# Score, joined-score and stream-state output matmuls of the HGRN2 heads rewritten as two 64-column halves

A Trainium2 kernel in raw Bass, reviewed for correctness before it was run.

## The reference

~~~python
import jax, jax.numpy as jnp
from jax import lax
import numpy as np
D_MODEL = 1024
BATCH = 1
SEQ = 1024
DEPTH = 2
DEC_BATCH = 8
DEC_SEQ = 16
PAST_LEN = 2048
CHUNK = 64
N_MIXERS = 2
N_CONV_LAYERS = (DEPTH + 1) // 2
N_HGRN_LAYERS = DEPTH // 2
CONV_K = 31
HG_HEADS = 8
HG_DK = D_MODEL // HG_HEADS
HG_DV = D_MODEL // HG_HEADS
HG_BLOCK = 16
D_FF = 2816
FFN_K = 3
EPS = 1e-6
kernel_name = 'hybrid_conformer_hgrn2_stream_step'
def rmsnorm(x, g):
    xf = x.astype(jnp.float32)
    y = xf * lax.rsqrt(jnp.mean(xf * xf, axis=-1, keepdims=True) + EPS)
    return (y * g.astype(jnp.float32)).astype(x.dtype)
def layernorm(x, g, b):
    xf = x.astype(jnp.float32)
    mu = jnp.mean(xf, axis=-1, keepdims=True)
    var = jnp.mean(jnp.square(xf - mu), axis=-1, keepdims=True)
    y = (xf - mu) * lax.rsqrt(var + EPS)
    return (y * g.astype(jnp.float32) + b.astype(jnp.float32)).astype(x.dtype)
def causal_dwconv(xp, w, b):
    c = xp.shape[-1]
    y = lax.conv_general_dilated(xp, w[:, None, :].astype(xp.dtype), (1,), 'VALID',
                                 dimension_numbers=('NWC', 'WIO', 'NWC'),
                                 feature_group_count=c)
    return y + b
def conv_module(h, buf, w_pw1, b_pw1, w_dw, b_dw, ln_g, ln_b, w_pw2, b_pw2):
    u = h @ w_pw1 + b_pw1
    a, gt = jnp.split(u, 2, axis=-1)
    glu = a * jax.nn.sigmoid(gt)
    xp = jnp.concatenate([buf.astype(glu.dtype), glu], axis=1)
    new_buf = xp[:, xp.shape[1] - (CONV_K - 1):]
    y = causal_dwconv(xp, w_dw, b_dw)
    y = jax.nn.silu(layernorm(y, ln_g, ln_b))
    return y @ w_pw2 + b_pw2, new_buf
def _to_blocks(a, pad, c):
    bsz, t, _ = a.shape
    a = jnp.pad(a, ((0, 0), (0, pad), (0, 0)))
    a = a.reshape(bsz, (t + pad) // HG_BLOCK, HG_BLOCK, HG_HEADS, c)
    return a.transpose(1, 0, 3, 2, 4)
def hgrn2_mix(h, s0, w_in, lb, norm_w, w_o):
    bsz, t, _ = h.shape
    proj = (h @ w_in).astype(jnp.float32)
    q, fl, iv, g = jnp.split(proj, 4, axis=-1)
    f = lb + (1.0 - lb) * jax.nn.sigmoid(fl)
    log_f = jnp.log(f)
    k = 1.0 - f
    pad = (-t) % HG_BLOCK
    qb = _to_blocks(q, pad, HG_DK)
    kb = _to_blocks(k, pad, HG_DK)
    ib = _to_blocks(iv, pad, HG_DV)
    lfb = _to_blocks(log_f, pad, HG_DK)
    mask = jnp.tril(jnp.ones((HG_BLOCK, HG_BLOCK), dtype=bool))
    def step(s, blk):
        qc, kc, ic, lfc = blk
        bcum = jnp.cumsum(lfc, axis=2)
        diff = bcum[:, :, :, None, :] - bcum[:, :, None, :, :]
        decay = jnp.where(mask[:, :, None], jnp.exp(jnp.minimum(diff, 0.0)), 0.0)
        scores = jnp.einsum('bhtk,bhsk,bhtsk->bhts', qc, kc, decay)
        o = (jnp.einsum('bhts,bhsv->bhtv', scores, ic)
             + jnp.einsum('bhtk,bhkv->bhtv', qc * jnp.exp(bcum), s))
        b_last = bcum[:, :, -1]
        s = (jnp.exp(b_last)[..., None] * s
             + jnp.einsum('bhsk,bhsv->bhkv', kc * jnp.exp(b_last[:, :, None] - bcum), ic))
        return s, o
    s_fin, o = lax.scan(step, s0.astype(jnp.float32), (qb, kb, ib, lfb))
    o = o.transpose(1, 0, 3, 2, 4).reshape(bsz, -1, HG_HEADS, HG_DV)[:, :t]
    o = o * lax.rsqrt(jnp.mean(o * o, axis=-1, keepdims=True) + EPS)
    o = o.reshape(bsz, t, D_MODEL) * norm_w.astype(jnp.float32) * jax.nn.silu(g)
    return o.astype(h.dtype) @ w_o, s_fin.astype(s0.dtype)
def conv_ffn(h, buf, w_up, b_up, w_dw, b_dw, w_down, b_down):
    u = h @ w_up + b_up
    xp = jnp.concatenate([buf.astype(u.dtype), u], axis=1)
    new_buf = xp[:, xp.shape[1] - (FFN_K - 1):]
    c = causal_dwconv(xp, w_dw, b_dw)
    a, v = jnp.split(c, 2, axis=-1)
    return (jax.nn.silu(a) * v) @ w_down + b_down, new_buf
def trunk(x, conv_bufs, hgrn_states, ffn_bufs, P):
    lb_p = jax.nn.softmax(P['hg_lb_logits'].astype(jnp.float32), axis=0)
    lbs = jnp.cumsum(lb_p, axis=0) - lb_p[0]
    conv_new, hgrn_new, ffn_new = [], [], []
    for i in range(DEPTH):
        j = i // N_MIXERS
        h = rmsnorm(x, P['norm_mix_w'][i])
        if i % N_MIXERS == 0:
            out, nb = conv_module(h, conv_bufs[j], P['cv_w_pw1'][j], P['cv_b_pw1'][j],
                                  P['cv_w_dw'][j], P['cv_b_dw'][j], P['cv_ln_g'][j],
                                  P['cv_ln_b'][j], P['cv_w_pw2'][j], P['cv_b_pw2'][j])
            conv_new.append(nb)
        else:
            out, ns = hgrn2_mix(h, hgrn_states[j], P['hg_w_in'][j], lbs[j],
                                P['hg_norm_w'][j], P['hg_w_o'][j])
            hgrn_new.append(ns)
        x = x + out
        h = rmsnorm(x, P['norm_ffn_w'][i])
        out, fb = conv_ffn(h, ffn_bufs[i], P['ff_w_up'][i], P['ff_b_up'][i], P['ff_w_dw'][i],
                           P['ff_b_dw'][i], P['ff_w_down'][i], P['ff_b_down'][i])
        ffn_new.append(fb)
        x = x + out
    y = rmsnorm(x, P['norm_final_w'])
    return y, jnp.stack(conv_new), jnp.stack(hgrn_new), jnp.stack(ffn_new)
def setup_inputs(seed: int = 0) -> dict:
    key = jax.random.key(seed)
    ks = iter(jax.random.split(key, 32))
    def nrm(shape, scale):
        return jax.random.normal(next(ks), shape, jnp.float32) * scale
    D, F = D_MODEL, D_FF
    NC, NH = N_CONV_LAYERS, N_HGRN_LAYERS
    return {
        'x_prompt': nrm((BATCH, SEQ, D), 1.0),
        'x_sample': nrm((DEC_BATCH, DEC_SEQ, D), 1.0),
        'cache_conv': nrm((NC, DEC_BATCH, CONV_K - 1, D), 0.5),
        'state_hgrn': nrm((NH, DEC_BATCH, HG_HEADS, HG_DK, HG_DV), 0.5),
        'cache_ffn': nrm((DEPTH, DEC_BATCH, FFN_K - 1, 2 * F), 1.0),
        'norm_mix_w': 1.0 + nrm((DEPTH, D), 0.02),
        'norm_ffn_w': 1.0 + nrm((DEPTH, D), 0.02),
        'norm_final_w': 1.0 + nrm((D,), 0.02),
        'cv_w_pw1': nrm((NC, D, 2 * D), D ** -0.5),
        'cv_b_pw1': nrm((NC, 2 * D), 0.02),
        'cv_w_dw': nrm((NC, CONV_K, D), CONV_K ** -0.5),
        'cv_b_dw': nrm((NC, D), 0.02),
        'cv_ln_g': 1.0 + nrm((NC, D), 0.02),
        'cv_ln_b': nrm((NC, D), 0.02),
        'cv_w_pw2': nrm((NC, D, D), D ** -0.5),
        'cv_b_pw2': nrm((NC, D), 0.02),
        'hg_w_in': nrm((NH, D, 4 * D), D ** -0.5),
        'hg_lb_logits': nrm((NH, D), 0.5),
        'hg_norm_w': 1.0 + nrm((NH, D), 0.02),
        'hg_w_o': nrm((NH, D, D), D ** -0.5),
        'ff_w_up': nrm((DEPTH, D, 2 * F), D ** -0.5),
        'ff_b_up': nrm((DEPTH, 2 * F), 0.02),
        'ff_w_dw': nrm((DEPTH, FFN_K, 2 * F), FFN_K ** -0.5),
        'ff_b_dw': nrm((DEPTH, 2 * F), 0.02),
        'ff_w_down': nrm((DEPTH, F, D), F ** -0.5),
        'ff_b_down': nrm((DEPTH, D), 0.02),
    }
def reference(x_prompt, x_sample, cache_conv, state_hgrn, cache_ffn,
              norm_mix_w, norm_ffn_w, norm_final_w,
              cv_w_pw1, cv_b_pw1, cv_w_dw, cv_b_dw, cv_ln_g, cv_ln_b, cv_w_pw2, cv_b_pw2,
              hg_w_in, hg_lb_logits, hg_norm_w, hg_w_o,
              ff_w_up, ff_b_up, ff_w_dw, ff_b_dw, ff_w_down, ff_b_down):
    P = dict(norm_mix_w=norm_mix_w, norm_ffn_w=norm_ffn_w, norm_final_w=norm_final_w,
             cv_w_pw1=cv_w_pw1, cv_b_pw1=cv_b_pw1, cv_w_dw=cv_w_dw, cv_b_dw=cv_b_dw,
             cv_ln_g=cv_ln_g, cv_ln_b=cv_ln_b, cv_w_pw2=cv_w_pw2, cv_b_pw2=cv_b_pw2,
             hg_w_in=hg_w_in, hg_lb_logits=hg_lb_logits, hg_norm_w=hg_norm_w, hg_w_o=hg_w_o,
             ff_w_up=ff_w_up, ff_b_up=ff_b_up, ff_w_dw=ff_w_dw, ff_b_dw=ff_b_dw,
             ff_w_down=ff_w_down, ff_b_down=ff_b_down)
    bp = x_prompt.shape[0]
    zero_conv = jnp.zeros((N_CONV_LAYERS, bp, CONV_K - 1, D_MODEL), x_prompt.dtype)
    zero_hgrn = jnp.zeros((N_HGRN_LAYERS, bp, HG_HEADS, HG_DK, HG_DV), jnp.float32)
    zero_ffn = jnp.zeros((DEPTH, bp, FFN_K - 1, 2 * D_FF), x_prompt.dtype)
    y_prompt, conv_p, hgrn_p, ffn_p = trunk(x_prompt, zero_conv, zero_hgrn, zero_ffn, P)
    y_sample, conv_s, hgrn_s, ffn_s = trunk(x_sample, cache_conv, state_hgrn, cache_ffn, P)
    return (y_prompt, y_sample, conv_p, hgrn_p, ffn_p, conv_s, hgrn_s, ffn_s)
_drawn_inputs = setup_inputs
def setup_inputs(seed=0):
    import zlib
    import numpy as np
    out = dict(_drawn_inputs(seed))
    spreads = {}
    factors = {'norm_final_w': 8.2,
     'cv_ln_g': 2.974,
     'cv_ln_b': 3.327,
     'hg_norm_w': 22.359,
     'cv_b_pw2': 2.715,
     'ff_b_dw': 3.55,
     'ff_b_down': 2.781}
    for name, (base, spread) in spreads.items():
        noise = np.random.default_rng([zlib.crc32(name.encode()), seed]).standard_normal(out[name].shape)
        drawn = base * np.exp(spread * noise) if base else spread * noise
        out[name] = __import__('jax').numpy.asarray(drawn.astype(out[name].dtype))
    for name, factor in factors.items():
        out[name] = (out[name] * factor).astype(out[name].dtype)
    return out
~~~

## The kernel before

This version passed the check below.

Parts that the change does not touch are left out, as marked.

~~~python
from contextlib import ExitStack
import concourse.bass as bass
from concourse import mybir
ALU = mybir.AluOpType
ACT = mybir.ActivationFunctionType
F32 = mybir.dt.float32
F32R = mybir.dt.float32r
U8 = mybir.dt.uint8
P = 128
D = 1024
SEQ = 1024
NB, NS = 8, 16
T = SEQ + NB * NS
KD = D // P
CONV_K = 31
HIST = CONV_K - 1
TOEPLITZ = (1, 3, 5, 6, 7)
BLK = 32
WPAD = 3 * BLK
FF = 2816
FT = FF // P
FGROUPS = FT // 2
HEADS = 8
EPS = 1e-6
NCH = 3
COLS = SEQ // BLK + NB
BANK_GROUPS = 12
CW = T // NCH
LAST_PROMPT = SEQ - 2 * CW
TCH = T // P
PCH = SEQ // P
HALF, SUB = T // 2, T // 4
PAIRS = KD // 2
PRODUCTS = 7
RING = 6
RING_AT = (4, 1, 3, 5, 0, 2)
REGION_AT = 224
PLAIN = (0, 1, FGROUPS - 1)
QUADS = (FT - 2 * len(PLAIN)) // 4
COUPLES = QUADS * KD // 4
UP_ROWS = FT + 2 * COUPLES
FFN_UNITS = 2 * len(PLAIN)
FFN_TILES = len(PLAIN) * KD
FFN_STORE = 3 * FT
HG_BIGS = 4 * HEADS
# ... lines 46 to 48 left out
U_HG = U_F0 + FFN_UNITS
U_WO = U_HG + HG_BIGS
U_F1 = U_WO + KD
D_F0 = U_F0
D_HG = D_F0 + FFN_STORE
D_F1 = D_HG + HG_BIGS + KD
UNITS = D_F1 + FFN_STORE
# ... lines 56 to 62 left out
T_HG = T_F0 + FFN_TILES
T_F1 = T_HG + KD
TILES = T_F1 + FFN_TILES
M_N0, M_F0, M_HG = 0, 3, 7
M_F1 = M_HG + 3
M_FIN = M_F1 + 4
Y_POOL = 2
# ... lines 70 to 73 left out
NPAR = 15
FW0, FW1, FW2, FBU, FBD = range(5)
LEVELS = 8
STREAM_LEVELS = 5
JOINED = (2, 4, 6)
A_CHUNKS = 5
WIDE = 6 * P // 4
def pw1_tile(what, c):
    return T_PW1 + PW1.index((what, c))
T_MEAN, T_VAR = pw1_tile("MEAN", 0), pw1_tile("VAR", 0)
BIGS = [("F", 0), ("Q", 0), ("V", 0)]
# ... lines 85 to 93 left out
SMALLS = []
# ... lines 95 to 111 left out
NARROW = ("SUM", "J2B", "J4B", "J6B", "NS")
# ... lines 113 to 133 left out
def build(nc, d_w, d_x, d_par, d_taps, d_ffp, d_fhist, d_chist, d_state, d_const, d_mask,
          o_y, o_convp, o_convs, o_hgp, o_hgs, o_ffn):
    with ExitStack() as ctx:
        def sb(name, shape, dt=F32):
            return ctx.enter_context(nc.sbuf_tensor(name, shape, dt))
        def sem(name):
            return ctx.enter_context(nc.semaphore(name))
        RSTD = sb("RSTD", [P, T])
        PAR = sb("PAR", [P, NPAR, KD])
        CONST = sb("CONST", [P, 2 * P + NB])
        IDENT = CONST[:, 0:P]
        ONES = CONST[:, P:2 * P]
        ROWM = CONST[:, 2 * P:2 * P + NB]
        NEG_MEAN = sb("NEG_MEAN", [P, P])[:]
        SMALL = sb("SMALL", [P, 3 + 2 * KD + TCH])
        EPSC = SMALL[:, 0:1]
        LB = SMALL[:, 1:1 + KD]
        OMLB = SMALL[:, 1 + KD:1 + 2 * KD]
        R9 = SMALL[:, 1 + 2 * KD:1 + 2 * KD + TCH]
        PAD = SMALL[:, 1 + 2 * KD + TCH:2 + 2 * KD + TCH]
        BSUM = SMALL[:, 2 + 2 * KD + TCH:]
        ARENA_F = 17664
        XB_LOW = 6 * 4 * HALF + 2 * HALF
        def over(name, at, shape, dt=F32):
            with ExitStack() as here:
                if at:
                    here.enter_context(nc.sbuf_tensor(name + "_at", [P, at], F32))
                return here.enter_context(nc.sbuf_tensor(name, shape, dt))
        X_AT, XH_AT, W_AT = 0, KD * T, 3 * KD * T
        HGA_AT = W_AT + 6 * 1024
        XB_A = over("XB_A", HGA_AT, [P, XB_LOW], F32R)
        XB_AF = over("XB_AF", HGA_AT, [P, XB_LOW])
        XB_B = over("XB_B", XH_AT, [P, 16 * 2 * HALF], F32R)
        XB_BF = over("XB_BF", XH_AT, [P, 16 * 2 * HALF])
        XB_X = over("XB_X", X_AT, [P, 4 * 2 * HALF], F32R)
        XB_XF = over("XB_XF", X_AT, [P, 4 * 2 * HALF])
        RAW0_AT, TMP_AT, GS_AT, FREE_AT, U_AT = 0, 2048, 3072, 3200, 6656
        WAY_B = over("WAY_B", HGA_AT, [P, 14 * T], F32R)
        WAY_BF = over("WAY_BF", HGA_AT, [P, 14 * T])
        TMP = over("TMP", XH_AT + TMP_AT, [P, 2, PAIRS * P])
        GS = over("GS", XH_AT + GS_AT, [P, NB * NS])
        OPS = over("OPS", W_AT, [P, RING, 1024], F32R)
        RAW = [over("RAW0", XH_AT + RAW0_AT, [P, 2, 1024]), over("RAW1", X_AT + 4 * T, [P, 2, 1024])]
        U = over("U", XH_AT + U_AT, [P, 2, 2 + SEQ + NB * (2 + NS)])
        C = over("C", X_AT + KD * T - 2 * (SEQ + NB * (2 + NS)), [P, 2, SEQ + NB * (2 + NS)])
        GR = over("GR", HGA_AT, [P, 2, T])
        GHL = [over(f"GHL{g}", HGA_AT + a * T, [P, 2, 2, T], F32R) for g, a in enumerate((2, 6, 0))]
        GR_END = over("GR_END", XH_AT, [P, 2, T])
        FDIAG = over("FDIAG", HGA_AT, [P, T])
        PRE_OUT = [over(f"PRE{o}", HGA_AT + (5 + 2 * o) * T, [P, 1024], F32R) for o in range(4)]
        XT_END = over("XT_END", XH_AT, [P, 2 * BLK * COLS])
        WT_END = over("WT_END", XH_AT + KD * T, [P, 4 * BLK * 2 * BLK])
        X = sb("X", [P, KD, T])
        XH = sb("XH", [P, KD, T], F32R)
        XL = sb("XL", [P, KD, T], F32R)
        WRAW = sb("WRAW", [P, 2, 1024])
        WH = sb("WH", [P, 2, 1024], F32R)
        WL = sb("WL", [P, 2, 1024], F32R)
        HGA = sb("HGA", [P, ARENA_F])
# ... lines 193 to 203 left out
        PW, SW = SEQ + BLK, 2 * BLK
        GLUS = [cut(PW + NB * SW, of=HGA) for _ in range(3)]
        WT_FLAT = cut(4 * BLK * SW, of=HGA)
        WT = WT_FLAT.rearrange("p (g t i) -> p g t i", g=BLK, t=2)
        TAPS = cut(CONV_K, KD, of=HGA)
        squares_at = at[0]
        XT = [cut(BLK, COLS, of=HGA) for _ in range(2)]
        XT_LAST = [XT_END[:, t * BLK * COLS:(t + 1) * BLK * COLS].rearrange("p (g b) -> p g b", g=BLK) for t in range(2)]
        WT_LAST = WT_END[:].rearrange("p (g t i) -> p g t i", g=BLK, t=2)
        BT = cut(COLS, BLK, of=HGA)
        STMP = cut(NB, BLK, of=HGA)
        at[0] = squares_at
        CSQ = cut(3, T, of=HGA)
        CACC = WT_FLAT[:, 2 * BLK * SW:2 * BLK * SW + T]
        at[0] = 4 * T
        LSQ = cut(NCH * KD, CW, of=HGA)
        EARLY = KD - 2
        MSUM = GLUS[2][:, 0:T]
        WP = GLUS[2][:, HIST:HIST + KD * WPAD].rearrange("p (c m) -> p c m", c=KD)
        WPD = nc.dram_tensor("taps_padded", [KD, P, WPAD], F32, kind="Internal").ap()
        EXT = 2 + SEQ + NB * (2 + NS)
        CE = EXT - 2
        at[0] = 3 * T
        DIAG = cut(T)
        at[0] = XB_LOW
        FFP = cut(2 * FT, 5)
        NEGB = cut(2 * FT)
        CB = cut(2 * FT)
        at[0] = 2 * (ARENA_F // 2) - 2 * T
        assert XB_LOW + 7 * 2 * FT <= at[0]
        FHIST = HGA[:, at[0]:at[0] + 4 * FT * NB].rearrange("p (a b) -> p a b", a=2 * FT)
        UOUT = HGA[:, at[0] + T:at[0] + T + 2 * FT * (2 + 2 * NB)].rearrange("p (a b) -> p a b", a=2 * FT)
        SQ_IN, ACC_IN = cut(1, T), cut(T)
        at[0] = 10 * T
        SQ = cut(2, T)
        ACC = cut(T)
        at[0] = 0
        QFS = [cut(T, of=HGA) for _ in range(2)]
        KRS = [cut(T, of=HGA) for _ in range(2)]
        FG = cut(T, of=HGA)
        TOT = cut(T, of=HGA)
        GATE = cut(T, of=HGA)
        VF_FLAT = cut(T, of=HGA)
        VF = VF_FLAT.rearrange("p (c t) -> p c t", c=TCH)
        VT = cut(TCH, P, of=HGA)
        KT = cut(TCH, P, of=HGA)
        SC = cut(TCH, P, of=HGA)
        OSQ = cut(TCH, P, of=HGA)
        SIN = cut(NB, P, of=HGA)
        ST = cut(PCH, P, of=HGA)
        VM = cut(NB, P, of=HGA)
        MASK = cut(LEVELS * P // 4, of=HGA).bitcast(U8).rearrange("p (l c) -> p l c", l=LEVELS)
        PRE_RAW = [HGA[:, (2 * a + 1) * T:(2 * a + 1) * T + 1024] for a in range(2)]
        OPKEPT = nc.dram_tensor("ops_kept", [2, PRODUCTS, P, 1024], F32, kind="Internal").ap()
        XKEPT = nc.dram_tensor("x_kept", [KD, P, T], F32, kind="Internal").ap()
        GKEPT = nc.dram_tensor("g_kept", [2, FT, P, T], F32, kind="Internal").ap()
        T1, NT2, NT3, B11, B21, B22, T4 = 3, 2, 4, 0, 1, 5, 6
        IN_X = {(T4, 1): 0, (T1, 2): 1, (B22, 2): 2, (NT2, 2): 3}
        XL_AT = KD * T
        IN_XH = {(NT3, 2): (XL_AT, 1), (T4, 2): (XL_AT + T, 2), (B11, 2): (XL_AT + 2 * T, 3),
# ... lines 264 to 266 left out
        BACK_AT = [RAW0_AT] + [IN_XH[sp][0] for sp in ((B11, 2), (B11, 3), (B21, 2), (B21, 3), (NT2, 3), (T1, 3), (NT3, 2))]
        def regained(m):
            return XB_BF[:, BACK_AT[m]:BACK_AT[m] + T]
        def xb(s, p, f32=False):
            if (s, p) in IN_X:
                at = IN_X[s, p] * T
# ... lines 273 to 301 left out
        PRE_ORDER = (B11, B21, T4, T1, NT3, NT2, B22)
        def tmp(t):
            return TMP[:, t, :].rearrange("p (k c) -> p k c", k=PAIRS)
        REGION = ((0, 6), (4, 4), (0, 6), (2, 2), (0, 6), (2, 2), (0, 6))
        OPENS = (0, 1, 3)
# ... lines 307 to 309 left out
        HIGHS = [(s, p) for p in range(2) for s in (B11, B21, NT2, T1, NT3, B22, T4)]
        HIGHS += [(T1, 2), (NT2, 2), (B22, 2), (NT3, 2), (B11, 2), (T4, 2), (B21, 2), (B11, 3), (T1, 3)]
        HIGHS += [(B21, 3), (NT2, 3), (NT3, 3), (T4, 3), (B22, 3)]
        LOWS = [(s, p) for p in range(2) for s in (B11, B21, NT2, T1, NT3, B22, T4)]
        LOWS += [(T1, 2), (NT2, 2), (NT3, 2), (B22, 2), (B11, 2), (T4, 2), (B21, 2), (B11, 3)]
        LOWS += [(B21, 3), (NT2, 3), (T1, 3), (NT3, 3), (B22, 3), (T4, 3)]
        LAST_LOW = (T4, 3)
        SUMS = [(s, p) for p in range(2) for s in (T1, NT2, NT3, T4)]
# ... lines 318 to 325 left out
        WAY_RING = 10
        WAY_RAW_AT = 6 * T
        WAY_RING_AT = WAY_RAW_AT + 1024
        WAY_SLOT = {(B11, 0): 9, (B21, 0): 13, (B22, 0): 1, (NT3, 0): 14, (T1, 0): 15, (NT2, 0): 0, (T4, 0): 10,
                    (B11, 1): 12, (B21, 1): 11, (B22, 1): 2, (NT3, 1): 3, (T1, 1): 4, (NT2, 1): 5, (T4, 1): 8}
        WAY_GATE = {B11: (0, 0), B21: (1, 0), B22: (1, 1), NT3: (0, 1)}
        WAY_HIGHS = (B11, B21, B22, T1, NT2, NT3, T4)
        WAY_LOWS = (B11, B21, NT2, T1, NT3, B22, T4)
        WAY_SUMS = (T1, NT2, NT3, T4)
        WAY_PREP = (("sum", T1), ("low", B11), ("sum", NT2), ("sum", NT3), ("sum", T4), ("low", B21), ("low", NT2),
                    ("low", T1), ("low", NT3), ("low", B22), ("low", T4))
        def way_x(q, s, p, f32=False):
            if q % 2:
                at = (2 * s + p) * T
# ... lines 340 to 387 left out
        BANKS = ctx.enter_context(nc.psum_tensor("BANKS", [P, 8, 512], F32))
        PS, MB = BANKS[:, 0:2 * NCH, :], BANKS[:, 2 * NCH:8, :]
        SMALL_AT = (NCH * 512, 2 * NCH * 512)
        FLAT = BANKS.rearrange("p b w -> p (b w)")
# ... lines 392 to 403 left out
        SUM_W = 40
        SPREADS = ((7, T - 512, T), (6, P, T - 512), (7, 0, P))
        def spread_in(bank, a, b):
            return BANKS[:, bank, 0:b - a]
        STREAM_SUMS = FLAT[:, SMALL_AT[0] + T:SMALL_AT[0] + T + P]
        def chunk(what, c):
            return small(what)[:, c * P:(c + 1) * P]
        def part_chunks(l, part):
# ... lines 412 to 414 left out
        def wide(h, part):
# ... lines 416 to 418 left out
            return home[:, 0:(TCH - A_CHUNKS) * WIDE]
        def joined_out(l, part, i, n=1):
            at = SMALL_AT[small_place(f"J{l}{part}")] + 2 * P * i
            return FLAT[:, at:at + 2 * P * n]
# ... lines 423 to 508 left out
        def third(k):
            return slice(k * CW, (k + 1) * CW)
        def lin(i, per, c):
            return i * per + c if per else c
# ... lines 513 to 540 left out
        def blocks(eng, c, quarters=range(4)):
            for q in quarters:
                own = slice(q * BLK, (q + 1) * BLK)
                for t in range(2):
                    taps = bass.AP(WPD.tensor, (c * P + q * BLK) * WPAD + (1 - t) * BLK,
                                   [[1, BLK], [WPAD, BLK], [1, BLK]])
                    if c < KD - 1:
                        eng.dma_start(WT[own, :, t, own], taps).then_inc(wt_in, 16)
                    else:
                        eng.dma_start(WT_LAST[own, :, t, own], taps).then_inc(last_in, 16)
        block = ctx.enter_context(nc.Block())
        @block.sync
        def _(sp):
# ... lines 554 to 708 left out
            for m in range(KD):
                u, cols = U_WO + m, slice(m * P, (m + 1) * P)
                sp.wait_ge(w_split, u - 1)
                of_heads = WRAW[:, u % 2, :].rearrange("p (h c) -> p h c", h=HEADS)
# ... lines 713 to 937 left out
        def _(pe):
            def free_slot(n, i=0, per=0):
                if per or n >= 2:
                    pe.wait_ge(ps_free[n % 2], lin(i, per // 2, n // 2))
            def product(n, parts, lows=None, hand_over=False, between=None):
                last = len(parts) - 1
                for k, (wh, wl, xh, xl) in enumerate(parts):
# ... lines 945 to 948 left out
                    for q, (w, x) in enumerate(((wh, xh), (wh, xl), (wl, xh))):
                        for c in range(NCH):
                            ins = nc.tensor.matmul(ps_bank(n, c), w, x[:, third(c)],
                                                   start=(k == 0 and q == 0), stop=(k == last and q == 2),
                                                   skip_group_check=between is not None)
                    if hand_over and k < last:
                        ins.then_inc(x_used, 1)
                return ins
            def big(n, u, i=0, per_n=0, per_u=0, lows=None, hand_over=False, between=None):
                pe.wait_ge(w_split, lin(i, per_u, u + 1))
                if between is not None:
# ... lines 960 to 972 left out
            def ffn(layer, t0, u0, m0, q0, last=None):
                def product_part(i, s, pairs):
                    r = PRODUCTS * (layer * UP_ROWS + i) + s
                    w, out = op(r), region(i, s)
                    for p in pairs:
# ... lines 978 to 980 left out
                        for q, (a, b) in enumerate(((0, 0), (0, 1), (1, 0))):
                            for c in range(2):
                                cols = slice(c * SUB, (c + 1) * SUB)
                                ins = nc.tensor.matmul(out[:, cols], w[:, a, p, :], x[:, b, cols],
                                                       start=s in OPENS and p == 0 and q == 0,
                                                       stop=p == PAIRS - 1 and q == 2, skip_group_check=True)
                    if p == PAIRS - 1:
                        ins.then_inc(up_done, 1)
# ... lines 989 to 1044 left out
                def way_couple(q, n):
                    for s in range(PRODUCTS):
                        for ab in range(2):
# ... lines 1048 to 1063 left out
                            for p in range(2):
# ... lines 1065 to 1067 left out
                                for k, (a, b) in enumerate(((0, 0), (0, 1), (1, 0))):
                                    for c in range(2):
                                        cols = slice(c * SUB, (c + 1) * SUB)
                                        ins = nc.tensor.matmul(out[:, cols], w[:, a, p, :], x[:, b, cols],
                                                               start=s in OPENS and p == 0 and k == 0,
                                                               stop=p == 1 and k == 2, skip_group_check=True)
                            ins.then_inc(up_done, 1)
                pe.wait_ge(read_v, read_no(layer, FT) - 1)
# ... lines 1076 to 1096 left out
            def convolved(c, g0=0, g1=BLK):
# ... lines 1098 to 1106 left out
                for g in range(g0, g1):
# ... lines 1108 to 1111 left out
                    for t in range(2):
                        blocks_of = xt[t][:, g, :].rearrange("p (r b) -> p r b", r=1).broadcast_to([P, times, COLS])
                        ins = nc.tensor.matmul(out, wt[:, g, t, :], blocks_of, start=t == 0, stop=t == 1,
                                               skip_group_check=True)
                if c == KD - 1:
                    if g1 % BANK_GROUPS == 0 or g1 == BLK:
# ... lines 1118 to 1120 left out
            PARTS = (0, 6, 11, 16, 20, 24, 28, 32)
            def with_conv(c):
                return lambda k: convolved(c, PARTS[k], PARTS[k + 1]) if k < KD - 1 else None
            def mean(k, c):
# ... lines 1125 to 1129 left out
                ins = nc.tensor.matmul(ps_bank(T_MEAN, c), NEG_MEAN, (MSUM if k < EARLY else X[:, k, :])[:, third(c)],
                                       start=k < EARLY, stop=k == KD - 1, skip_group_check=True)
                if k == KD - 1:
                    ins.then_inc(mean_full, 1)
            def first_unit():
                wh, wl = [[w[:, 0, k * P:(k + 1) * P] for k in range(KD)] for w in (WH, WL)]
                def row(w, x, k, start=False, stop=False):
                    for c in range(NCH):
                        ins = nc.tensor.matmul(ps_bank(T_PW1, c), w[k], x[:, k, third(c)], start=start, stop=stop)
# ... lines 1139 to 1189 left out
            def variance(c):
                if c == 0:
                    free_slot(T_VAR)
                for p in range(KD // 2):
                    pe.wait_ge(pair_rdy, KD // 2 * c + p + 1)
                    for t in range(NCH):
                        ins = nc.tensor.matmul(ps_bank(T_VAR, c)[:, t * P:(t + 1) * P],
                                               LSQ[:, KD * c + 2 * p, t * P:(t + 1) * P], ONES,
                                               start=p == 0 and t == 0, stop=p == KD // 2 - 1 and t == NCH - 1,
                                               skip_group_check=True)
                ins.then_inc(var_full, 1)
            def spread_norm(c):
# ... lines 1202 to 1220 left out
            def ln_row(j, c, k):
# ... lines 1222 to 1224 left out
                for q, (w, x) in enumerate(((wh, XH), (wh, XL), (wl, XH))):
                    ins = nc.tensor.matmul(ps_bank(T_PW2 + j, c), w, x[:, k, third(c)],
                                           start=(k == 0 and q == 0), stop=(k == KD - 1 and q == 2),
                                           skip_group_check=True)
                return ins
            for c in range(NCH - 1):
# ... lines 1231 to 1240 left out
            def part(what, h, k0, k1, lows=None):
# ... lines 1242 to 1249 left out
                for k in range(k0, k1):
                    if lows is not None:
                        pe.wait_ge(x_lo, lows + k + 1)
                    wh, wl = WH[:, s, k * P:(k + 1) * P], WL[:, s, k * P:(k + 1) * P]
                    for q, (w, x) in enumerate(((wh, XH), (wh, XL), (wl, XH))):
                        for c in range(NCH):
                            if k == 0 and q == 0 and a > 1:
                                if c < NCH - 1:
                                    pe.wait_ge(a_bank, (NCH - 1) * (a - 2) + c + 1)
                                else:
                                    pe.wait_ge(a_free, a)
                            ins = nc.tensor.matmul(big_place(what, h)[:, c, :], w, x[:, k, third(c)],
                                                   start=(k == 0 and q == 0), stop=(k == KD - 1 and q == 2),
                                                   skip_group_check=True)
                if k1 == KD:
                    ins.then_inc(a_full, 1)
            def first_values():
                a = big_no("V", 0)
                s = (U_HG + a) % 2
                pe.wait_ge(w_split, U_HG + a + 1)
                for c in range(NCH):
                    if c < NCH - 1:
                        pe.wait_ge(bank_read, c + 1)
                    else:
                        emptied_big(pe, "F", 0)
                    for k in range(KD):
                        wh, wl = WH[:, s, k * P:(k + 1) * P], WL[:, s, k * P:(k + 1) * P]
                        for q, (w, x) in enumerate(((wh, XH), (wh, XL), (wl, XH))):
                            ins = nc.tensor.matmul(big_place("V", 0)[:, c, :], w, x[:, k, third(c)],
                                                   start=(k == 0 and q == 0), stop=(k == KD - 1 and q == 2))
                ins.then_inc(a_full, 1)
            def take(what, h):
                n = small_rank(what, h)
                if n:
                    pe.wait_ge(s_free[small_place(what)], n)
                elif small_place(what):
                    pe.wait_ge(mb_free, M_HG + 3)
                else:
                    emptied_big(pe, "Q", 0)
            def scores(l, h):
                if l == 0:
                    emptied_big(pe, "Q", h)
                elif h == 0:
                    emptied_big(pe, "V", h)
                pe.wait_ge(kq, h * (LEVELS + 1) + l + 1)
                what = f"L{l}"
                take(what, h)
                for c in range(TCH):
                    a = slice(c * P, (c + 1) * P)
                    ins = nc.tensor.matmul(chunk(what, c), KRS[h % 2][:, a], QFS[h % 2][:, a], start=True, stop=True)
                ins.then_inc(s_full, 1)
            def joined(l, part, h):
                n = 2 * JOINED.index(l) + (part == "B")
                pe.wait_ge(kq, h * (LEVELS + 1) + 3 + n)
                pe.wait_ge(q_wide, 2 * len(JOINED) * h + n + 1)
                take(f"J{l}{part}", h)
                c0, c1 = part_chunks(l, part)
                for c in range(c0, c1):
                    q = wide(h, part)[:, (c - c0) * WIDE:(c - c0 + 1) * WIDE]
                    ins = nc.tensor.matmul(joined_out(l, part, c - c0)[:, 0:WIDE], KRS[h % 2][:, c * P:(c + 1) * P], q,
                                           start=True, stop=True)
                if (l, part) == (JOINED[1], "B"):
                    a = slice(PCH * P, T)
                    ins = nc.tensor.matmul(joined_out(l, part, PCH - c0)[:, 0:P], KRS[h % 2][:, a], QFS[h % 2][:, a],
                                           start=True, stop=True)
                ins.then_inc(s_full, 1)
            def values(h):
                emptied_big(pe, "V", h)
                take("VT", h)
                if h:
                    stream_sums()
                for c in range(TCH):
                    ins = nc.tensor.transpose(chunk("VT", c), VF[:, c, :], IDENT)
                ins.then_inc(s_full, 1)
            def stream_sums():
                nc.tensor.matmul(STREAM_SUMS, ONES, OSQ[:, PCH, :], start=True, stop=True)
            def keys(h):
                pe.wait_ge(kq, (h + 1) * (LEVELS + 1))
                take("KT", h)
                for c in range(TCH):
                    ins = nc.tensor.transpose(chunk("KT", c), KRS[h % 2][:, c * P:(c + 1) * P], IDENT)
                ins.then_inc(s_full, 1)
            def stream_states(h):
                emptied_small(pe, "KT", h)
                pe.wait_ge(vm_rdy, h + 1)
                take("NS", h)
                for b in range(0, NB, 4):
                    rows = slice(b * NS, (b + 4) * NS)
                    ins = nc.tensor.matmul(small("NS")[:, b * P:(b + 4) * P], KT[rows, PCH, :], VM[rows, b:b + 4, :],
                                           start=True, stop=True)
                ins.then_inc(s_full, 1)
            def state_steps(h):
                take("DS", h)
                for c in range(PCH):
                    ins = nc.tensor.matmul(chunk("DS", c), KT[:, c, :], VT[:, c, :], start=True, stop=True)
                ins.then_inc(s_full, 1)
            def outputs(h):
                emptied_small(pe, "DS", h)
                pe.wait_ge(state_in, 16 * (h + 1))
                take("O", h)
                q = QFS[h % 2]
                for c in range(TCH):
                    nc.tensor.matmul(chunk("O", c), VT[:, c, :], SC[:, c, :], start=True, stop=c in (0, PCH))
                    if 0 < c < PCH:
                        nc.tensor.matmul(chunk("O", c), ST[:, c - 1, :], q[:, c * P:(c + 1) * P],
                                         start=False, stop=True)
                for b in range(NB):
                    a = PCH * P + b * NS
                    ins = nc.tensor.matmul(chunk("O", PCH)[:, b * NS:(b + 1) * NS], SIN[:, b, :],
                                           q[:, a:a + NS], start=False, stop=True, skip_group_check=True)
                ins.then_inc(s_full, 1)
            def sums(h):
                pe.wait_ge(osq_rdy, h + 1)
                take("SUM", h)
                if h == HEADS - 1:
                    emptied_small(pe, "O", h)
                    stream_sums()
                squares = OSQ.rearrange("p c t -> p (c t)")
                for a in range(0, SEQ, 512):
                    ins = nc.tensor.matmul(small("SUM")[:, a:a + 512], ONES, squares[:, a:a + 512], start=True, stop=True)
                ins.then_inc(s_full, 1)
            part("F", 0, 0, KD, lows=P_HG)
            part("Q", 0, 0, 5)
            stats(M_HG, Q_HG)
            part("Q", 0, 5, KD)
            first_values()
            scores(0, 0)
            part("G", 0, 0, 4)
            scores(1, 0)
            part("G", 0, 4, KD)
            for h in range(HEADS - 2):
                if h:
                    part("G", h, 0, 2)
                    sums(h - 1)
                    part("G", h, 2, 3)
                    scores(0, h)
                    part("G", h, 3, 5)
                    scores(1, h)
                    part("G", h, 5, KD)
                joined(2, "A", h)
                part("V", h + 1, 0, 1)
                joined(2, "B", h)
                part("V", h + 1, 1, 3)
                values(h)
                part("V", h + 1, 3, 6)
                joined(4, "A", h)
# ... lines 1396 to 1456 left out
            def first_out(k0, k1, highs=True, lows=True):
# ... lines 1458 to 1462 left out
                for k in range(k0, k1):
                    wh, wl = WH[:, s, k * P:(k + 1) * P], WL[:, s, k * P:(k + 1) * P]
                    if highs:
                        pe.wait_ge(x_hi, P_WO + k + 1)
                        for q, w in enumerate((wh, wl)):
                            for c in range(NCH):
                                nc.tensor.matmul(ps_bank(T_HG, c), w, XH[:, k, third(c)], start=(k == 0 and q == 0),
                                                 stop=False, skip_group_check=True)
                    if lows:
                        pe.wait_ge(x_lo, P_WO + k + 1)
                        for c in range(NCH):
                            ins = nc.tensor.matmul(ps_bank(T_HG, c), wh, XL[:, k, third(c)], start=False,
                                                   stop=k == KD - 1, skip_group_check=True)
                if k1 == KD:
                    ins.then_inc(ps_full, 1)
            first_out(0, 3, lows=False)
            keys(h)
            first_out(3, 4, lows=False)
            state_steps(h)
            stream_states(h)
            first_out(4, 6, lows=False)
            outputs(h)
            first_out(0, 1, highs=False)
            sums(h)
            first_out(1, 6, highs=False)
            first_out(6, KD - 1)
            def projected(m, k0, k1):
# ... lines 1490 to 1498 left out
                for k in range(k0, k1):
# ... lines 1500 to 1502 left out
                    for q, (w, x) in enumerate(((wh, XH), (wh, XL), (wl, XH))):
                        for c in range(NCH):
                            ins = nc.tensor.matmul(ps_bank(T_HG + m, c), w, x[:, k, third(c)],
                                                   start=(k == 0 and q == 0), stop=(k == KD - 1 and q == 2),
                                                   skip_group_check=True)
                    if m == KD - 1 and k < KD - 1:
                        ins.then_inc(x_used, 1)
                if k1 == KD:
                    ins.then_inc(ps_full, 1)
            def last_out():
                k, s = KD - 1, U_WO % 2
                wh, wl = WH[:, s, k * P:(k + 1) * P], WL[:, s, k * P:(k + 1) * P]
                for c in range(NCH):
                    pe.wait_ge(x_hi, P_WO + KD + c)
                    for w in (wh, wl):
                        nc.tensor.matmul(ps_bank(T_HG, c), w, XH[:, k, third(c)], start=False, stop=False,
                                         skip_group_check=True)
                    pe.wait_ge(x_lo, P_WO + KD + c)
                    ins = nc.tensor.matmul(ps_bank(T_HG, c), wh, XL[:, k, third(c)], start=False, stop=True,
                                           skip_group_check=True)
                ins.then_inc(ps_full, 1)
            projected(1, 0, KD - 1)
# ... lines 1525 to 1536 left out
            def fin_sum(c):
# ... lines 1538 to 1540 left out
                for squares in (ACC, SQ[:, 1, :]):
                    if squares is not ACC:
                        pe.wait_ge(last_sq, c + 1)
                    for t in range(NCH):
                        a = c * CW + t * P
                        ins = nc.tensor.matmul(MB[:, c % 2, t * P:(t + 1) * P], squares[:, a:a + P], ONES,
                                               start=squares is ACC and t == 0,
                                               stop=squares is not ACC and t == NCH - 1, skip_group_check=True)
                ins.then_inc(fin_sums, 1)
            def fin_over(c, twice):
# ... lines 1551 to 1571 left out
        def _(act):
            A = nc.scalar.activation
# ... lines 1574 to 1611 left out
            def history_out(c):
                act.wait_ge(glu_done, c + 1)
                act.dma_start(o_convs[c], streams(c)[:, :, NS:NS + HIST]).then_inc(cache_out[c % 3], 16)
                act.dma_start(o_convp[:, c, :], GLUS[c % 3][:, SEQ:SEQ + HIST]).then_inc(cache_out[c % 3], 16)
            def first_of_sum():
# ... lines 1617 to 1638 left out
            def new_streams(c):
                act.wait_ge(stmp_rdy, TOEPLITZ.index(c) + 1)
                A(X[:, c, SEQ:T].rearrange("p (b s) -> p b s", b=NB), STMP[:, :, 0:NS], ACT.Copy).then_inc(str_rdy, 1)
            sigmoid(0)
            history_out(0)
# ... lines 1644 to 1713 left out
            def ffn(layer, t0, m0, q0, gain, late):
# ... lines 1715 to 1823 left out
                def tap(i, half):
# ... lines 1825 to 1837 left out
                    ac.inc(A(UOUT[:, at, 2:].rearrange("p (b s) -> p b s", b=NB),
                             U[:, half, 2 + SEQ:].rearrange("p (b s) -> p b s", b=NB)[:, :, NS:NS + 2],
                             ACT.Identity, bias=bias))
                def silu(i):
# ... lines 1842 to 1968 left out
            def load_state(h):
                act.dma_start(SIN, d_state[h]).then_inc(state_in, 16)
            def flat(v):
                return v.rearrange("p c t -> p (c t)")
# ... lines 1973 to 1981 left out
            def stream_root():
                return A(OSQ[:, PCH, :], STREAM_SUMS, ACT.Sqrt, bias=EPSC, scale=1.0 / P)
            def root(h):
                full_small(act, "SUM", h)
# ... lines 1986 to 1992 left out
            def states_out(h):
                emptied_small(act, "DS", h)
                act.dma_start(o_hgp[h], ST[:, PCH - 1, :]).then_inc(state_out, 16)
                emptied_small(act, "NS", h)
                act.dma_start(o_hgs[h], VM).then_inc(state_out, 16)
            def output_of(h):
# ... lines 1999 to 2007 left out
            def widened(l, h):
                n = len(JOINED) * h + JOINED.index(l)
                act.wait_ge(q_rdy, n + 1)
                if n == 0:
# ... lines 2012 to 2015 left out
                for part in "AB":
                    c0, c1 = part_chunks(l, part)
                    q = QFS[h % 2][:, c0 * P:c1 * P].rearrange("p (g w) -> p g w", w=4 * m)[:, :, m:]
                    w = wide(h, part)[:, 0:(c1 - c0) * WIDE].rearrange("p (g w) -> p g w", w=6 * m)[:, :, 0:3 * m]
                    A(w, q, ACT.Copy).then_inc(q_wide, 1)
            load_state(0)
# ... lines 2022 to 2094 left out
        def _(dve):
            V = nc.vector
# ... lines 2097 to 2101 left out
            for b in range(3):
                V.memset(GLUS[b][:, 0:HIST], 0.0)
                V.memset(GLUS[b][:, SEQ + HIST:PW], 0.0)
                dc.inc(V.memset(GLUS[b][:, PW:].rearrange("p (b s) -> p b s", b=NB)[:, :, HIST + NS:SW], 0.0))
            dve.wait_ge(const_in, 32)
            V.tensor_reduce(BSUM, PAR[:, C_BDW, :], mybir.AxisListType.X, ALU.add).then_inc(mg_rdy, 1)
# ... lines 2108 to 2153 left out
            def glu_of(c):
                xc, x_str, glu, g_str = glu_parts(c)
                g_new, s_new, n = glu[:, HIST:HIST + SEQ], g_str[:, :, HIST:HIST + NS], pw1_tile("V", c)
                dve.wait_ge(hist_in[c % 3], 16 * (c // 3 + 1))
                if c == 2:
# ... lines 2159 to 2168 left out
            SUMS = MB.rearrange("p b w -> p (b w)")
# ... lines 2170 to 2398 left out
            def ffn(layer, t0, m0, bias, hand_over):
# ... lines 2400 to 2411 left out
                R_STREAMS = RSTD[:, SEQ:T].rearrange("p (b s) -> p b s", b=NB)
# ... lines 2413 to 2586 left out
            def key(h):
                mine()
                V.tensor_scalar(KRS[h % 2], FG, -1.0, 1.0, ALU.mult, ALU.add).then_inc(kq, 1)
            def totals():
                for l in range(1, LEVELS):
# ... lines 2592 to 2596 left out
            def pick(l, h):
# ... lines 2598 to 2603 left out
                V.copy_predicated(SC[:, 0:n, :], MASK[:, l:l + 1, :].broadcast_to([P, n, P]),
                                  small(what)[:, 0:n * P].rearrange("p (c t) -> p c t", c=n)
                                  ).then_inc(s_free[small_place(what)], 1)
            def own(h):
                full_small(dve, "L0", h)
                emptied_big(dve, "Q", h)
                V.tensor_tensor(QFS[h % 2], QFS[h % 2], FG, ALU.mult).then_inc(kq, 1)
                pick(0, h)
            def raised(l, h):
# ... lines 2613 to 2622 left out
            def widened(l, h):
                m = 1 << (l - 1)
                a, w = tot[l - 1]
                dve.wait_ge(q_rdy, len(JOINED) * h + JOINED.index(l) + 1)
                if l == JOINED[0]:
                    if h == 0:
# ... lines 2629 to 2726 left out
            def stream_states(h):
# ... lines 2728 to 2733 left out
                vm = VM.rearrange("p b v -> p (b v)")
                V.tensor_tensor(vm, vm, small("NS"), ALU.add).then_inc(s_free[small_place("NS")], 1)
            def output_low(k):
                dve.wait_ge(x_hi, P_WO + k + 1)
# ... lines 2738 to 2876 left out
def kernel(x_prompt, x_sample, cache_conv, state_hgrn, cache_ffn,
# ... lines 2878 to 2911 left out
    of = [dict(zip("QFVG", (w_in[k * HEADS + h] for k in range(4))),
               W=w_o[:, :, h, :].transpose(1, 0, 2).reshape(P, 1024)) for h in range(HEADS)]
# ... lines 2914 to 2944 left out
    for name, a in ins.items():
        a = np.ascontiguousarray(a)
        arrays["in_" + name] = a
        args.append(nc.dram_tensor("in_" + name, a.shape, mybir.dt.from_np(a.dtype), kind="ExternalInput").ap())
    outs = {"y": [KD, P, T], "convp": [P, KD, HIST], "convs": [KD, P, NB, HIST], "hgp": [HEADS, P, P],
            "hgs": [HEADS, P, NB, P], "ffn": [2, P, 2 * FT, 2 + 2 * NB]}
    for name, shape in outs.items():
        args.append(nc.dram_tensor("out_" + name, shape, F32, kind="ExternalOutput").ap())
# ... lines 2953 to 2964 left out
~~~

## The change

Within a 128-token chunk, levels 0 to 5 only pair tokens that lie in the same 64-token half. The change therefore computes just the two diagonal 64-by-64 blocks for `scores` and for the stream chunk of the level-4 join, and just the two diagonal 64-by-96 blocks for the joins at 2 and 4. The join at 6, whose group is the whole chunk, keeps its full product. The per-stream state term in `outputs` is split by output partition. Each pair of halves then lands on two different column tiles of the PE array, which can work at the same time.

~~~diff
--- before.py
+++ after.py
@@ -1285,8 +1285,14 @@
                 elif small_place(what):
                     pe.wait_ge(mb_free, M_HG + 3)
                 else:
                     emptied_big(pe, "Q", 0)
+            HALVES = (slice(0, P // 2), slice(P // 2, P))
+            def near_scores(out, h, c):
+                k, q = KRS[h % 2][:, c * P:(c + 1) * P], QFS[h % 2][:, c * P:(c + 1) * P]
+                for own in HALVES:
+                    ins = nc.tensor.matmul(out[own, own], k[:, own], q[:, own], start=True, stop=True)
+                return ins
             def scores(l, h):
                 if l == 0:
                     emptied_big(pe, "Q", h)
                 elif h == 0:
@@ -1294,10 +1300,9 @@
                 pe.wait_ge(kq, h * (LEVELS + 1) + l + 1)
                 what = f"L{l}"
                 take(what, h)
                 for c in range(TCH):
-                    a = slice(c * P, (c + 1) * P)
-                    ins = nc.tensor.matmul(chunk(what, c), KRS[h % 2][:, a], QFS[h % 2][:, a], start=True, stop=True)
+                    ins = near_scores(chunk(what, c), h, c)
                 ins.then_inc(s_full, 1)
             def joined(l, part, h):
                 n = 2 * JOINED.index(l) + (part == "B")
                 pe.wait_ge(kq, h * (LEVELS + 1) + 3 + n)
@@ -1305,14 +1310,16 @@
                 take(f"J{l}{part}", h)
                 c0, c1 = part_chunks(l, part)
                 for c in range(c0, c1):
                     q = wide(h, part)[:, (c - c0) * WIDE:(c - c0 + 1) * WIDE]
-                    ins = nc.tensor.matmul(joined_out(l, part, c - c0)[:, 0:WIDE], KRS[h % 2][:, c * P:(c + 1) * P], q,
-                                           start=True, stop=True)
+                    out, k = joined_out(l, part, c - c0)[:, 0:WIDE], KRS[h % 2][:, c * P:(c + 1) * P]
+                    if l == JOINED[-1]:
+                        ins = nc.tensor.matmul(out, k, q, start=True, stop=True)
+                    else:
+                        for own, of in zip(HALVES, (slice(0, WIDE // 2), slice(WIDE // 2, WIDE))):
+                            ins = nc.tensor.matmul(out[own, of], k[:, own], q[:, of], start=True, stop=True)
                 if (l, part) == (JOINED[1], "B"):
-                    a = slice(PCH * P, T)
-                    ins = nc.tensor.matmul(joined_out(l, part, PCH - c0)[:, 0:P], KRS[h % 2][:, a], QFS[h % 2][:, a],
-                                           start=True, stop=True)
+                    ins = near_scores(joined_out(l, part, PCH - c0)[:, 0:P], h, PCH)
                 ins.then_inc(s_full, 1)
             def values(h):
                 emptied_big(pe, "V", h)
                 take("VT", h)
@@ -1354,10 +1361,11 @@
                         nc.tensor.matmul(chunk("O", c), ST[:, c - 1, :], q[:, c * P:(c + 1) * P],
                                          start=False, stop=True)
                 for b in range(NB):
                     a = PCH * P + b * NS
-                    ins = nc.tensor.matmul(chunk("O", PCH)[:, b * NS:(b + 1) * NS], SIN[:, b, :],
-                                           q[:, a:a + NS], start=False, stop=True, skip_group_check=True)
+                    for own in HALVES:
+                        ins = nc.tensor.matmul(chunk("O", PCH)[own, b * NS:(b + 1) * NS], SIN[:, b, own],
+                                               q[:, a:a + NS], start=False, stop=True, skip_group_check=True)
                 ins.then_inc(s_full, 1)
             def sums(h):
                 pe.wait_ge(osq_rdy, h + 1)
                 take("SUM", h)
~~~

## The check

The check is the build for the chip, then a run in the instruction-level simulator with its race detector on. The run must end, and the outputs must be finite and agree with the reference within bounds. The ways it can end:

A. it passes
B. a data race: two accesses to the same memory (SBUF, PSUM or DRAM) that nothing orders, a PSUM bank conflict among them
C. a semaphore race: a wait that different increments can meet, or an increment or clear that is not ordered with a wait and can change what the wait sees
D. deadlock or hang: instructions wait on each other for ever, whether the build finds the cycle, the simulator stops, or the run times out
E. NaN or inf turns up in an output or on the way
F. wrong values: finite, but they differ from the reference by more than the check allows
G. a read of memory that was never written or still holds another tile's data, or an access out of bounds
H. the build refuses the kernel: no space, an operand or instruction that the hardware rules do not allow, or a check of the builder such as low-precision accumulation
I. the chip stops the program with an error

## The review, before the run

**Unwritten score blocks (least trusted).** Each 128×128 score chunk now leaves two 64×64 blocks untouched, and each halved join leaves two 64×96 blocks. `pick` still reads the whole region: `V.copy_predicated(SC[:, 0:n, :], MASK..., small(what)[:, 0:n * P]...)`. The question is whether a selected element can fall in a stale block.
- Level l pairs tokens inside a group of 2^l, with `m = 1 << (l - 1)`. L0 and L1 need groups of 1 and 2.
- The join at 2 works in groups of 4m = 8, and the join at 4 in groups of 32. Both divide 64.
- The join at 6 has 4m = 128 and crosses the halves. `if l == JOINED[-1]` keeps it whole.
- Stream chunks hold 16-token sequences, so they stay inside a half.

A selected element is therefore always freshly written. The stale ones are only predicated away.

**Never-written PSUM.** Some stale words might never have been written before head 0. One candidate is the last columns of bank 3, because `ps_bank` products fill 384 of 512 columns and Toeplitz groups fill 480. Such words would be NaN in the simulator. A predicated copy leaves `SC` alone there, so the NaN would not reach a matmul. Danger remains only if a hidden joined pick does arithmetic on the full block, or if the simulator rejects the read itself. The joined pick is not shown. Its selection depends on the partition s, so it has to be masked in some way.

**Wide layout.** `widened` maps each 4m columns of q to 6m columns, contiguous by group.
- m = 2 gives 16 groups of 12 columns, which is 192.
- m = 8 gives 4 groups of 48, which is 192.
- Half of `WIDE` is 96, which is 8 or 2 whole groups and exactly 64 tokens.

So `out[own, of]`, `k[:, own]` and `q[:, of]` agree.

**Tile position.** The operands start at partition 0 with K = 128 and M = 64. The outputs start at PSUM partition 0 or 64. By the Trainium skill's TensorE page, the output's start partition selects the column tile, and 64 is a legal start. The operands visible here are F32 cuts of `HGA`, not F32R. N is 16, 64 or 96, and no output crosses a bank. `stream_states` already uses 64-row tiles with one increment on its last matmul.

**Concurrent writes to one bank.** The Trainium skill's PSUM page allows different column tiles to write disjoint partitions of one bank at the same time. The two halves own different quadrants, so there is no collision between them.

**Written bits.** Each score half is a complete group, `start=True, stop=True`. Clearing bits for quadrants 2 and 3 disturbs no open sum. In `outputs`, the full `VT`×`SC` matmul for chunk `PCH` sets the bits on all 128 partitions of its columns. Both halves then add with `start=False`. Chunk `PCH` begins at column 1024 of its place, so no other chunk of `O` shares the third bank with it, and no later start clears it before the loop over b. Rows `own` of the result equal `SIN[:, b, own].T @ q`, so the split is exact.

**Semaphores.** `near_scores` returns its second matmul. `scores`, `joined` and `outputs` each still issue one `then_inc(s_full, 1)` on the last instruction. The waits on `kq`, `q_wide`, `state_in` and `s_free` are unchanged, so all counts hold over eight heads. Matmuls finish in program order, so one increment covers both tiles.

**Reuse in flight.** `take` still precedes every first write of a place. `SIN`, `KRS`, `QFS` and the wide buffers are read before the same final increment. The stale words that DVE reads were last written by earlier PE matmuls, which that increment also orders.

**Python scope.** `own`, `of`, `k` and `out` are local names. `HALVES` is bound before the calls that use it.

**Numerics.** Every selected element keeps the same K = 128 contraction in fp32.

A 82%, B 2%, C 1%, D 1%, E 4%, F 3%, G 3%, H 4%, I 0%.

Forecast: A.

## The result

The version read memory that it had not written, or went out of bounds.

~~~text
RuntimeError: Attempt to read data for psum tensor BANKS (id: 1) accessed memory that's partially uninitialized
~~~

## The repair

A later version passed the same check. Against the failing version:

~~~diff
--- before.py
+++ after.py
@@ -1281,44 +1281,44 @@
             def take(what, h):
                 n = small_rank(what, h)
                 if n:
                     pe.wait_ge(s_free[small_place(what)], n)
                 elif small_place(what):
                     pe.wait_ge(mb_free, M_HG + 3)
                 else:
                     emptied_big(pe, "Q", 0)
             HALVES = (slice(0, P // 2), slice(P // 2, P))
-            def near_scores(out, h, c):
+            def near_scores(out, h, c, halves=HALVES):
                 k, q = KRS[h % 2][:, c * P:(c + 1) * P], QFS[h % 2][:, c * P:(c + 1) * P]
-                for own in HALVES:
+                for own in halves:
                     ins = nc.tensor.matmul(out[own, own], k[:, own], q[:, own], start=True, stop=True)
                 return ins
             def scores(l, h):
                 if l == 0:
                     emptied_big(pe, "Q", h)
                 elif h == 0:
                     emptied_big(pe, "V", h)
                 pe.wait_ge(kq, h * (LEVELS + 1) + l + 1)
                 what = f"L{l}"
                 take(what, h)
                 for c in range(TCH):
-                    ins = near_scores(chunk(what, c), h, c)
+                    ins = near_scores(chunk(what, c), h, c, HALVES if l or h else (slice(0, P),))
                 ins.then_inc(s_full, 1)
             def joined(l, part, h):
                 n = 2 * JOINED.index(l) + (part == "B")
                 pe.wait_ge(kq, h * (LEVELS + 1) + 3 + n)
                 pe.wait_ge(q_wide, 2 * len(JOINED) * h + n + 1)
                 take(f"J{l}{part}", h)
                 c0, c1 = part_chunks(l, part)
                 for c in range(c0, c1):
                     q = wide(h, part)[:, (c - c0) * WIDE:(c - c0 + 1) * WIDE]
                     out, k = joined_out(l, part, c - c0)[:, 0:WIDE], KRS[h % 2][:, c * P:(c + 1) * P]
-                    if l == JOINED[-1]:
+                    if l == JOINED[-1] or (h == 0 and l == JOINED[0]):
                         ins = nc.tensor.matmul(out, k, q, start=True, stop=True)
                     else:
                         for own, of in zip(HALVES, (slice(0, WIDE // 2), slice(WIDE // 2, WIDE))):
                             ins = nc.tensor.matmul(out[own, of], k[:, own], q[:, of], start=True, stop=True)
                 if (l, part) == (JOINED[1], "B"):
                     ins = near_scores(joined_out(l, part, PCH - c0)[:, 0:P], h, PCH)
                 ins.then_inc(s_full, 1)
             def values(h):
                 emptied_big(pe, "V", h)
~~~

## Which parts matter

Each of these was run through the same check:

- only the part of the repair at lines 1290 to 1292 (from `def near_scores(out, h, c):`) of the failing version: read memory that it had not written, or went out of bounds, as before
- only the part of the repair at lines 1315 to 1315 (from `if l == JOINED[-1]:`) of the failing version: read memory that it had not written, or went out of bounds, as before
- the repair without its part at lines 1304 to 1304 (from `ins = near_scores(chunk(what, c), h, c)`) of the failing version: read memory that it had not written, or went out of bounds, as before
- the repair without its part at lines 1315 to 1315 (from `if l == JOINED[-1]:`) of the failing version: passed the check

## Why

**The fault.** The change to `scores` replaced one 128×128 product per chunk by `out[own, own]` for two halves. Each chunk then receives two 64×64 diagonal blocks. Rows 0–63 × columns 64–127 and rows 64–127 × columns 0–63 get no write.

The reader was not narrowed. `own(h)` runs `pick(0, h)`, whose `copy_predicated` takes `small(what)[:, 0:n * P]` on all 128 partitions. The mask decides what lands in `SC`. It does not shrink the region read from PSUM.

In later heads the skipped words hold earlier results. In head 0 some had no earlier writer, and the simulator refused the read as "partially uninitialized".

**Where the unwritten words probably lie.** T = 1024 + 8·16 = 1152, so CW = 1152 / 3 = 384, while a bank holds 512 words. The big products write `third(c)` into `big_place(what, h)[:, c, :]`, which is 384 columns per bank.

Nine chunks need 1152 columns. `SMALL_AT` is (1536, 3072), and only 4096 − 3072 = 1024 columns remain at the second place. L0 therefore fits only at 1536, in banks 3, 4 and the start of 5. The branch of `take` that waits on `emptied_big(pe, "Q", 0)` agrees with this.

At that place chunk 3 covers columns 384–511 of bank 3, and chunk 7 the same columns of bank 4. These are the columns the big products leave out. Before the change, the full products of L0 filled them ahead of the first read.

**What the runs decide.**
- The repair without line 1304 fails as before. Without line 1315 it passes. So the full L0 product in head 0, `HALVES if l or h else (slice(0, P),)`, is the part that removes the fault.
- With `(slice(0, P),)`, `near_scores` issues the old 128×128 product. Every word of L0's nine chunks is then written before the first pick.
- The new `halves=HALVES` parameter only makes that call possible. Applied alone it changes no instruction, and it failed as before.
- Line 1315, the full join at 2 in head 0, is not needed. Alone it failed, and the repair passed without it. The words read there had already been written by then.
- L1 in head 0, the join at 4 with its stream chunk, and the split state term in `outputs` stay halved in the passing version. They are cleared.

**Cure or silence.** For the read, it is a cure: the words have a writer before their reader. The values picked were never shown to be wrong. Levels 0 and 1 pair tokens in groups of 1 and 2, so no selected element should lie in a skipped block. Heads after the first still read old but written words there and rely on the mask to drop them. The passing run bears out that the outputs are right.

**Not settled.** The message names only `BANKS`, not the instruction or the columns. That `pick(0, 0)` is the refused read is inferred from L0 being the decisive write and `pick(0, h)` its direct reader. The exact words depend on `small`, `small_place` and on what the earlier convolution and FFN products wrote in banks 3 and 4, which are not printed.

## On a chip

Probably no harm: by the Trainium skill's PSUM page nothing resets PSUM data within a process, and a fresh process reads 0.0 there, so the read would return old bytes rather than fail. That the predicated copy then drops those bytes rests on the code's masking, which is only partly printed; no chip run is shown.

## The review in hindsight

The review named the cause and chose another letter. Under "Never-written PSUM" it pointed at the last columns of bank 3, with 384 of 512 columns filled, and listed "if the simulator rejects the read itself" as one of two remaining dangers. It then gave G 3% and A 82% without closing that condition.

Two steps went wrong. It let "The stale ones are only predicated away" carry the forecast, though that settles values and not the read: `pick` passes all 128 partitions of `0:n * P` to the instruction as an input. It also asserted that "The stale words that DVE reads were last written by earlier PE matmuls", which its own second section had left open.

The printed code allowed the narrowing: L0 fits only at column 1536, chunks 3 and 7 fall on columns 384–511 of banks 3 and 4, and the big products stop at 384. The old full product was the only writer that the printed lines place there before head 0's first pick; where the convolution and FFN products write is left out. The checks of halves, wide layout, tile positions and semaphore counts were borne out by the passing version.

## What to carry to other kernels

When a change makes a producer write less of a buffer, compare the new written region with every reader's full access pattern, not only with the elements a mask selects. Treat a predicated copy as a read of all of its input: the simulator refuses PSUM words that were never written. Check the first trip separately, because later trips can be covered by leftovers that the first one does not have. If only the first trip lacks a writer, a full-size write there can supply one; that the leftovers are dropped in later trips still rests on the mask and has to be checked.
